# A change to a kernel

A Trainium2 kernel in raw Bass. Each change is traced through the code before it is run; then its result is given, and at the end why.

## The inputs

From the reference program:

~~~python
D_MODEL = 1024
BATCH = 1
SEQ = 512
DEPTH = 1
N_HEADS = 8
HEAD_DIM = 64
V_DIM = 2 * HEAD_DIM
ROPE_THETA = 10000.0
Q_BLOCK = 128
SSM_GROUP = 16
SSM_GROUPS = 32
SSM_WIDTH = SSM_GROUP * SSM_GROUPS
SSM_STATE = 64
DT_MIN = 0.001
DT_MAX = 0.1
D_FF = 2816
CONV_WIDTH = 3
EPS = 1e-6
QK_COLS = N_HEADS * 2 * HEAD_DIM
V_COLS = N_HEADS * V_DIM
GATE_COLS = 2 * D_MODEL
IN_COLS = 2 * QK_COLS + V_COLS + SSM_WIDTH + GATE_COLS
N_ATTN_HEADS = 8
ATTN_WIDTH = N_ATTN_HEADS * HEAD_DIM
DILATED_PATTERNS = ((128, 1), (512, 4), (2048, 16))
SPAN = 128
MAX_DILATION = 16
PAD_MULT = MAX_DILATION * SPAN
LRU_WIDTH = D_MODEL // 2
N_LRU_BLOCKS = 8
LRU_BLOCK = LRU_WIDTH // N_LRU_BLOCKS
CONV_WIDTH_2 = 4
LRU_C = 8.0
MIX_WIDTH = ATTN_WIDTH + LRU_WIDTH
IN_WIDTH = 3 * ATTN_WIDTH + 2 * LRU_WIDTH
D_FF_2 = 4 * D_MODEL
NORM_EPS = 1e-6
_drawn_inputs = setup_inputs
def setup_inputs(seed=0):
    out = dict(first_inputs(seed))
    for name, value in second_inputs(seed + 1).items():
        if name != "x":
            out[name + "_2"] = value
    return out
def setup_inputs(seed=0):
    import zlib
    import numpy as np
    out = dict(_drawn_inputs(seed))
    spreads = {}
    factors = {'q_norm_gain': 4.401,
     'k_norm_gain': 5.575,
     'lambda_q1': 64.0,
     'subln_gain': 3.762,
     'ssm_a_re': 64.0,
     'ssm_a_im': 32.296,
     'ssm_log_dt': 34.336,
     'ssm_b_re': 45.744,
     'ssm_b_im': 46.008,
     'ssm_c_re': 45.88,
     'ssm_c_im': 45.752,
     'b_glu': 49.986,
     'norm2_gain': 3.644,
     'conv_b': 3.052,
     'b_rgate_2': 64.0,
     'b_igate_2': 64.0,
     'mix_norm_pre_2': 7.285,
     'mix_norm_post_2': 8.0,
     'mlp_norm_pre_2': 8.0,
     'mlp_norm_post_2': 8.0,
     'conv_b_2': 8.0}
    for name, (base, spread) in spreads.items():
        noise = np.random.default_rng([zlib.crc32(name.encode()), seed]).standard_normal(out[name].shape)
        drawn = base * np.exp(spread * noise) if base else spread * noise
        out[name] = __import__('jax').numpy.asarray(drawn.astype(out[name].dtype))
    for name, factor in factors.items():
        out[name] = (out[name] * factor).astype(out[name].dtype)
    return out
~~~

## The kernel

This version passes the check below. Parts that the changes do not touch are left out, as marked.

~~~python
from contextlib import ExitStack
import concourse.bass as bass
from concourse import mybir
P = 128
T = 512
D = 1024
KT = D // P
HEADS = 8
QB = T // P
FF1 = 2816 // P
FF2 = 4096 // P
SSM_T = 512 // P
LANE_T = 2048 // P
PAIRS = 4
LRU_T = 512 // P
CHUNK = 8
EPS = 1e-6
LAM_INIT = 0.8 - 0.6
TWO_PI = 6.283185307179586
RING = 4
BIG = 12582912.0
F32 = mybir.dt.float32
F32R = mybir.dt.float32r
BF16 = mybir.dt.bfloat16
ALU = mybir.AluOpType
ACT = mybir.ActivationFunctionType
AX = mybir.AxisListType
C_ID, C_ONES, C_BLK, C_ROT, C_MULT, C_EPS, C_EPS64, C_HPI = 0, 128, 256, 384, 512, 1024, 1025, 1026
N_CONST = 1028
M_ID, M_TRI, M_UNI = 0, 128, 256
N_MASK = 256 + 512
PARAMS = {}
# ... lines 33 to 39 left out
N_PARAM = _at
def chunks_of(tiles):
    return [(a, min(a + CHUNK, tiles)) for a in range(0, tiles, CHUNK)]
def ffn_order(tiles):
    n = len(chunks_of(tiles))
    out = [("up", 0)]
    for c in range(1, n):
        out += [("up", c), ("down", c - 1)]
    return out + [("down", n - 1)]
# ... lines 49 to 67 left out
UNITS = unit_order()
UNIT = {name: n for n, name in enumerate(UNITS)}
TILE = {}
TILES_AFTER = []
_o = 0
for _n in UNITS:
    if _n[0] in ("glu", "ssm"):
        TILE[(_n[0], 2 * _n[1])] = _o
        TILE[(_n[0], 2 * _n[1] + 1)] = _o + 1
        _o += 2
    else:
        TILE[_n] = _o
        _o += 1
    TILES_AFTER.append(_o)
SPLIT = {}
_o = 0
# ... lines 84 to 87 left out
GR_AT = [[], [0], [1], [], [2, 3]]
SRC = {}
_o = 0
for _n, _w in (("norm1", 8), ("s", 4), ("mix", 8), ("norm2", 8), ("act", FF1), ("norm3", 8), ("rec", 4),
               ("act2", FF2)):
    SRC[_n] = _o
    _o += _w
(L_DT, L_Z, L_TH, L_N, L_R, L_MAG, L_TANH, L_S, L_C, L_SIN, L_CM1, L_COS, L_NR, L_NI, L_CR, L_CI,
 L_T1, L_T2, L_T3) = range(19)
L_POW = 19
GATES_FIRST, GATES_LAST = 3, 1
GATE_STEPS = (16 - GATES_FIRST - GATES_LAST) * KT // LANE_T
GATE_AT = [[GATES_FIRST + n for n in range(16 - GATES_FIRST - GATES_LAST) if (n * KT + KT - 1) // GATE_STEPS == t]
           for t in range(LANE_T)]
PI_1, PI_2, PI_3 = 6.28125, 0.0019350051879882812, 3.0199159795074593e-07
def aux_order():
    x, y, s = [("stat", 1), "lam"], [], []
    for t in range(LANE_T):
        x.append(("br", t))
        y.append(("bi", t))
    for h in range(HEADS + 2):
        g = h - 1
        if 0 <= g < HEADS:
            x.append(("vt", g))
            s += [("s", g, 0), ("s", g, 1)]
        if h >= 2:
            y.append(("pv", h - 2))
        if 0 <= g < HEADS:
            s += [("t", g, 0), ("t", g, 1)]
        if h < HEADS:
            x.append(("ssq_k", h))
            y.append(("rot_k", h))
        if h >= 2:
            x.append(("ssq_o", h - 2))
        if 0 <= g < HEADS:
            s += [("s", g, 2), ("s", g, 3)]
        if h < HEADS:
            x.append(("ssq_q", h))
            y.append(("rot_q", h))
        if 0 <= g < HEADS:
            s += [("t", g, 2), ("t", g, 3)]
    x += [("stat", 2), ("stat", 3)]
    for t in range(LRU_T):
        x.append(("rg", t))
        y.append(("ig", t))
    for j in range(PAIRS + 1):
        if j > 0:
            for i in (0, 2):
                s += [("p", j - 1, i), ("p", j - 1, i + 1), ("t2", j - 1, i), ("t2", j - 1, i + 1)]
            y.append(("pv2", j - 1))
        if j < PAIRS:
            x.append(("vt2", j))
    x += [("stat", n) for n in (4, 5, 6)]
    return x, y, s
EXPS = {name: n for n, name in enumerate(u for u in aux_order()[2] if u[0] in ("s", "p"))}
XUSE, YUSE, SUSE = ({name: n for n, name in enumerate(names)} for names in aux_order())
def build(nc, weights, x_dram, consts, rope, masks, params, ssm_b, ssm_c, lru_w, out):
    with ExitStack() as ctx:
        def sb(name, shape, dt=F32, scope=ctx):
            return scope.enter_context(nc.sbuf_tensor(name, shape, dt))
        def sem(name):
            return ctx.enter_context(nc.semaphore(name))
        w_raw = sb("w_raw", [P, RING, KT, P])
        w_hi = sb("w_hi", [P, RING, KT, P], F32R)
        w_lo = sb("w_lo", [P, RING, KT, P], F32R)
        x_hi = sb("x_hi", [P, KT, T], F32R)
        x_lo = sb("x_lo", [P, KT, T], F32R)
        cst = sb("cst", [P, N_CONST])
        msk = sb("msk", [P, N_MASK], BF16)
        prm = sb("prm", [P, N_PARAM])
        hid = sb("hid", [P, KT, T])
        nrm = sb("nrm", [P, 2, T])
        sqr = sb("sqr", [P, 2, T])
        rstd = sb("rstd", [P, T])
        lam_t = sb("lam_t", [P, 8])
        lcf = sb("lcf", [P, 8, LRU_T])
        with ExitStack() as first:
            gates = sb("gates", [P, 16, T], scope=first)
            y5 = sb("y5", [P, SSM_T, T], scope=first)
            with ExitStack() as s:
                b_in = sb("b_in", [P, SSM_T, 2, P], scope=s)
                c_out = sb("c_out", [P, 2, LANE_T * 32], scope=s)
                lane = sb("lane", [P, L_POW + 9, LANE_T], scope=s)
                powers = sb("powers", [P, 2, LANE_T, 64], scope=s)
                rot = sb("rot", [P, 3, 2, T], scope=s)
                rot_m = sb("rot_m", [P, 2, T // 2], scope=s)
                v_m = sb("v_m", [P, 2, T], scope=s)
                xs = sb("xs", [P, 2, 4, T], scope=s)
            with ExitStack() as s:
                rtab = sb("rtab", [P, 2, T], scope=s)
                kq_raw = sb("kq_raw", [P, 2, T], scope=s)
                kq_rs = sb("kq_rs", [P, 3, T], scope=s)
                rope_a = sb("rope_a", [P, 2, T], scope=s)
                kk = sb("kk", [P, 2, T], scope=s)
                qq = sb("qq", [P, 2, T], scope=s)
                v_raw = sb("v_raw", [P, T], scope=s)
                vv = sb("vv", [P, 2, QB, P], scope=s)
                pr = sb("pr", [P, 2, 2, T], scope=s)
                pa = sb("pa", [P, 2, T], scope=s)
                pt = sb("pt", [P, QB, T], scope=s)
                soft = sb("soft", [P, 2, 8], scope=s)
            mix_hi = sb("mix_hi", [P, KT, T], F32R, scope=first)
            mix_lo = sb("mix_lo", [P, KT, T], F32R, scope=first)
        with ExitStack() as s:
            act_hi = sb("act_hi", [P, 2, CHUNK, T], F32R, scope=s)
            act_lo = sb("act_lo", [P, 2, CHUNK, T], F32R, scope=s)
            cnv = sb("cnv", [P, 2, T], scope=s)
            hsrc = sb("hsrc", [P, 2, T], scope=s)
            cu = sb("cu", [P, 2, T], scope=s)
        acc = sb("acc", [P, KT, T])
        with ExitStack() as s:
            mx2_hi = sb("mx2_hi", [P, KT, T], F32R, scope=s)
            mx2_lo = sb("mx2_lo", [P, KT, T], F32R, scope=s)
            xc = sb("xc", [P, LRU_T, T], scope=s)
            tt = sb("tt", [P, LRU_T, T], scope=s)
            lru_b = sb("lru_b", [P, 2, LRU_T, P], scope=s)
            kk2 = sb("kk2", [P, 2, T], scope=s)
            qq2 = sb("qq2", [P, 2, T], scope=s)
            v_raw2 = sb("v_raw2", [P, T], scope=s)
            vv2 = sb("vv2", [P, QB, P], scope=s)
# ... lines 208 to 210 left out
        pt2 = acc[:, 4:8].rearrange("p (n c) (b q) -> p n c b q", c=2, q=P)
        with ExitStack() as s:
            act2_hi = sb("act2_hi", [P, 2, CHUNK, T], F32R, scope=s)
            act2_lo = sb("act2_lo", [P, 2, CHUNK, T], F32R, scope=s)
# ... lines 215 to 222 left out
        def mix(m):
            return gates[:, 8 + m]
        def psum(name, shape):
            return ctx.enter_context(nc.psum_tensor(name, shape, F32))
        pg = [psum(f"pg{b}", [P, T]) for b in range(2)]
        px, py = psum("px", [P, T]), psum("py", [P, T])
        ps = [psum(f"ps{b}", [P, 2, T]) for b in range(2)]
        w_landed = [sem(f"w_landed{s}") for s in range(RING)]
        hi_done, lo_done = sem("hi_done"), sem("lo_done")
        tile_done = sem("tile_done")
        pg_free = [sem(f"pg_free{b}") for b in range(2)]
        px_full, px_free = sem("px_full"), sem("px_free")
        py_full, py_free = sem("py_full"), sem("py_free")
        ps_full, ps_free = sem("ps_full"), [sem(f"ps_free{b}") for b in range(2)]
        src_done, xhi_done, xlo_done = sem("src_done"), sem("xhi_done"), sem("xlo_done")
        x_landed = [sem(f"x_landed{n}") for n in range(4)]
        m_landed = sem("m_landed")
        c_landed, p_landed, s_landed, r_landed, l_landed, x2_landed = (
            sem(n) for n in ("c_landed", "p_landed", "s_landed", "r_landed", "l_landed", "x2_landed"))
        stored = sem("stored")
        sq_done, sq_read, rstd_ready = sem("sq_done"), sem("sq_read"), sem("rstd_ready")
        sq5_read, gained = sem("sq5_read"), sem("gained")
        lane_act, lane_dve, lam_dve = sem("lane_act"), sem("lane_dve"), sem("lam_dve")
        tab_act, tab_dve = sem("tab_act"), sem("tab_dve")
        in_add, scanned = sem("in_add"), sem("scanned")
        out_mul, x_mul, y_mm, ya_free = sem("out_mul"), sem("x_mul"), sem("y_mm"), sem("ya_free")
        gelu_done = sem("gelu_done")
        act_c, dve_c = sem("act_c"), sem("dve_c")
        roped, maxed, combed, o_sq, o_done = (sem(n) for n in ("roped", "maxed", "combed", "o_sq", "o_done"))
        rs_k, rs_q, rs_o = sem("rs_k"), sem("rs_q"), sem("rs_o")
        cnv_act, silu_done, res_done, fin_done = sem("cnv_act"), sem("silu_done"), sem("res_done"), sem("fin_done")
        fin_mul, fin_pool = sem("fin_mul"), sem("fin_pool")
        xc_act, xc_done, la_done, tt_dve, tt_act, lru_h = (sem(n) for n in ("xc_act", "xc_done", "la_done", "tt_dve", "tt_act", "lru_h"))
        pv2_hi, cnv_done, gelu2_done, acc_done = sem("pv2_hi"), sem("cnv_done"), sem("gelu2_done"), sem("acc_done")
        ident = cst[:, C_ID:C_ID + P]
        ones = cst[:, C_ONES:C_ONES + P]
        block_ones = cst[:, C_BLK:C_BLK + P]
        rotate = cst[:, C_ROT:C_ROT + P]
        mult = cst[:, C_MULT:C_MULT + T]
        ident_b = msk[:, M_ID:M_ID + P]
        def par(name, i=0):
            a, w = PARAMS[name]
            return prm[:, a + i:a + i + 1]
        def pars(name):
            a, w = PARAMS[name]
            return prm[:, a:a + w]
        def cc(i):
            return cst[:, i:i + 1]
        def evacuated(eng, name):
            eng.wait_ge(pg_free[TILE[name] % 2], TILE[name] // 2 + 1)
        def px_read(eng, name):
            eng.wait_ge(px_free, XUSE[name] + 1)
        def py_read(eng, name):
            eng.wait_ge(py_free, YUSE[name] + 1)
        def ps_read(eng, name):
            eng.wait_ge(ps_free[SUSE[name] % 2], SUSE[name] // 2 + 1)
        def ps_ready(eng, name):
            eng.wait_ge(ps_full, SUSE[name] + 1)
            return ps[SUSE[name] % 2]
        block = ctx.enter_context(nc.Block())
        @block.sync
        def _(sp):
            for n in range(4):
                sp.dma_start(hid[:, 2 * n:2 * n + 2], x_dram[:, 2 * n:2 * n + 2]).then_inc(x_landed[n], 16)
            def weights_to(u):
                sp.dma_start(w_raw[:, u], weights[u].rearrange("p (k m) -> p k m", k=KT)).then_inc(w_landed[u], 16)
            sp.dma_start(cst[:], consts).then_inc(c_landed, 16)
            weights_to(0)
            sp.dma_start(prm[:], params).then_inc(p_landed, 16)
            weights_to(1)
            sp.dma_start(msk_raw, masks).then_inc(m_landed, 16)
            sp.dma_start(b_in[:], ssm_b).then_inc(s_landed, 16)
            sp.dma_start(c_in[:], ssm_c).then_inc(s_landed, 16)
            weights_to(2)
            weights_to(3)
            full = len(UNITS) // RING
            with sp.Fori(1, full) as r:
                for s in range(RING):
                    sp.wait_ge(lo_done, r * RING + (s + 1 - RING))
                    sp.dma_start(w_raw[:, s], weights[r * RING + s].rearrange("p (k m) -> p k m", k=KT))\
                        .then_inc(w_landed[s], 16)
            for u in range(full * RING, len(UNITS)):
                sp.wait_ge(lo_done, u + 1 - RING)
                sp.dma_start(w_raw[:, u % RING], weights[u].rearrange("p (k m) -> p k m", k=KT))\
                    .then_inc(w_landed[u % RING], 16)
            for k in range(KT):
                sp.wait_ge(fin_pool if k % 2 else fin_done, k // 2 + 1)
                sp.dma_start(out[:, k], hid[:, k]).then_inc(stored, 16)
            sp.wait_ge(stored, 16 * KT)
        @block.gpsimd
        def _(pool):
            def lo(u, s):
                pool.wait_ge(hi_done, u + 1)
                pool.tensor_tensor(w_lo[:, s], w_raw[:, s], w_hi[:, s].bitcast(F32), ALU.subtract)\
                    .then_inc(lo_done, 1)
            g0 = UNIT[("gate", 0)]
            u = g0 + GATES_FIRST + 2
            for v in range(u):
                lo(v, v % RING)
            for t in range(LANE_T):
                v = vz[:, t % 2]
                px_read(pool, ("br", t))
                py_read(pool, ("bi", t))
                pool.tensor_tensor(v[:, 0], v[:, 0], v_m[:, 0], ALU.add).then_inc(in_add, 1)
                pool.tensor_tensor(v[:, 1], v[:, 1], v_m[:, 1], ALU.subtract).then_inc(in_add, 1)
                for _ in GATE_AT[t]:
                    lo(u, u % RING)
                    u += 1
                pool.wait_ge(scanned, t + 1)
                if t >= 2:
                    pool.wait_ge(y_mm, t - 1)
                pool.tensor_tensor(xs[:, t % 2, 2], v[:, 0], rot[:, t % 3, 1], ALU.mult)
                pool.tensor_tensor(xs[:, t % 2, 3], v[:, 1], rot[:, t % 3, 0], ALU.mult).then_inc(x_mul, 1)
            while u % RING:
                lo(u, u % RING)
                u += 1
            full = len(UNITS) // RING
            with pool.Fori(u // RING, full) as r:
                for s in range(RING):
                    lo(r * RING + s, s)
            for u in range(full * RING, len(UNITS)):
                lo(u, u % RING)
            for m in range(1, KT, 2):
# ... lines 346 to 348 left out
        def _(pe):
            def tile(u, o, xh, xl, first_split=None, ks=range(KT), off=0, ahead_of=None):
                s, bank = u % RING, pg[o % 2]
                pe.wait_ge(lo_done, u + 1)
                if o >= 2:
                    pe.wait_ge(pg_free[o % 2], o // 2)
                ks = list(ks)
                for n, k in enumerate(ks):
                    if ahead_of is not None:
                        ahead_of(k)
                    if first_split is not None:
                        pe.wait_ge(xlo_done, first_split + n + 1)
                    wh, wl = w_hi[:, s, off + k, :], w_lo[:, s, off + k, :]
                    pe.matmul(bank[:], wh, xh(k), start=n == 0, stop=False)
                    pe.matmul(bank[:], wh, xl(k), start=False, stop=False)
                    last = pe.matmul(bank[:], wl, xh(k), start=False, stop=n == len(ks) - 1)
                last.then_inc(tile_done, 1)
            def named(name, xh, xl, **kw):
                tile(UNIT[name], TILE[name], xh, xl, **kw)
            def model(t_hi, t_lo):
                return (lambda k: t_hi[:, k]), (lambda k: t_lo[:, k])
            XH, XL = model(x_hi, x_lo)
            def x_use(name):
                if XUSE[name] > 0:
                    pe.wait_ge(px_free, XUSE[name])
            def y_use(name):
                if YUSE[name] > 0:
                    pe.wait_ge(py_free, YUSE[name])
            def s_use(name):
                n = SUSE[name]
                if n >= 2:
                    pe.wait_ge(ps_free[n % 2], n // 2)
                return ps[n % 2]
            def statistic(n):
                x_use(("stat", n))
                pe.wait_ge(sq_read, (KT - 2) * (n if n < 5 else n - 1))
                pe.matmul(px[:], ones, sq_sum[:], start=True, stop=False)
                pe.wait_ge(sq_done, KT * n)
                pe.matmul(px[:], ones, sqr[:, (KT - 1) % 2], start=False, stop=True).then_inc(px_full, 1)
            def stat5(k):
                if k == 0:
                    x_use(("stat", 5))
                pe.wait_ge(sq_done, KT * 4 + k + 1)
                pe.matmul(px[:], ones, sqr[:, k % 2], start=k == 0, stop=k == KT - 1)\
                    .then_inc(px_full if k == KT - 1 else sq5_read, 1)
# ... lines 394 to 396 left out
            pe.wait_ge(lam_dve, 1)
            pe.matmul(px[:, 0:2], ones, lam_t[:, 0:2], start=True, stop=True).then_inc(px_full, 1)
            for t in range(SSM_T):
                named(("u", t), XH, XL, first_split=SPLIT["norm1"] if t == 0 else None)
            def y_step(t):
                j, bank = t % 4, ps[(t // 4) % 2]
                if j == 0 and t >= 8:
                    pe.wait_ge(ya_free, t // 4 - 1)
                pe.wait_ge(out_mul, t + 1)
                pe.wait_ge(x_mul, t + 1)
                rows = bank[32 * j:32 * j + 32, 0, :]
                for n in range(4):
                    last = pe.matmul(rows, c_out[:, n // 2, 32 * t:32 * t + 32], xs[:, t % 2, n], start=n == 0, stop=n == 3)
                last.then_inc(y_mm, 1)
            for g in range(GATES_FIRST):
                named(("gate", g), XH, XL)
            def gate_step(n):
                name = ("gate", GATES_FIRST + n // KT)
                k, o, slot = n % KT, TILE[name], UNIT[name] % RING
                bank = pg[o % 2]
                if k == 0:
                    pe.wait_ge(lo_done, UNIT[name] + 1)
                    pe.wait_ge(pg_free[o % 2], o // 2)
                wh, wl = w_hi[:, slot, k, :], w_lo[:, slot, k, :]
# ... lines 421 to 425 left out
            def input_step(t):
                j = t % 4
                for c, (bank, use, full, name) in enumerate(((px, x_use, px_full, "br"),
                                                             (py, y_use, py_full, "bi"))):
                    use((name, t))
                    pe.matmul(bank[:], b_in[32 * j:32 * j + 32, t // 4, c, :], hid[32 * j:32 * j + 32, t // 4, :],
                              start=True, stop=True).then_inc(full, 1)
            pe.wait_ge(s_landed, 32)
            evacuated(pe, ("u", SSM_T - 1))
            evacuated(pe, ("u", SSM_T - 2))
            input_step(0)
            for t in range(LANE_T):
# ... lines 438 to 440 left out
                    input_step(t + 1)
                if t > 0:
                    y_step(t - 1)
            for g in range(16 - GATES_LAST, 16):
                named(("gate", g), XH, XL)
            y_step(LANE_T - 1)
            def scores(h, i):
                bank, w = s_use(("s", h, i)), P * (i + 1)
                if h == 0 and i == 0:
                    pe.wait_ge(ya_free, SSM_T)
                pe.wait_ge(roped, 2 * h + 2)
                for c in range(2):
                    r = slice(64 * c, 64 * c + 64)
                    pe.matmul(bank[:, c, 0:w], qq[r, h % 2, P * i:P * i + P], kk[r, h % 2, 0:w], start=True, stop=False)
                for c in range(2):
                    last = pe.matmul(bank[:, c, P * i:w], ident_b, msk[:, M_TRI:M_TRI + P], start=False, stop=True)
                last.then_inc(ps_full, 1)
            def turn(h, i):
                bank = s_use(("t", h, i))
                pe.wait_ge(combed, 4 * h + i + 1)
                for j in range(i + 1):
                    last = pe.transpose(bank[:, 0, P * j:P * j + P], pa[:, i % 2, P * j:P * j + P], ident)
                last.then_inc(ps_full, 1)
            def kq_sums(h, name, n):
                x_use(("ssq_" + name, h))
                evacuated(pe, (name, h))
                pe.matmul(px[:], block_ones, kq_sq[n], start=True, stop=True).then_inc(px_full, 1)
                y_use(("rot_" + name, h))
                pe.matmul(py[:], rotate, kq_raw[:, n], start=True, stop=True).then_inc(py_full, 1)
            def glu(m):
                tile(UNIT[("glu", m // 2)], TILE[("glu", m)], XH, XL, first_split=SPLIT["g"] if m == 0 else None,
                     ks=range(4), off=4 * (m % 2))
            for h in range(HEADS + 2):
                g = h - 1
                attends = 0 <= g < HEADS
                if h < HEADS:
                    named(("k", h), XH, XL)
                if attends:
                    x_use(("vt", g))
                    evacuated(pe, ("v", g))
                    for j in range(QB):
                        last = pe.transpose(px[:, P * j:P * j + P], v_raw[:, P * j:P * j + P], ident)
                    last.then_inc(px_full, 1)
                    scores(g, 0)
                    scores(g, 1)
                if h == HEADS + 1:
                    glu(2)
                if h >= 2:
                    y_use(("pv", h - 2))
                    px_read(pe, ("vt", h - 2))
                    ps_read(pe, ("t", h - 2, 2))
                    ps_read(pe, ("t", h - 2, 3))
                    for j in range(QB):
                        last = pe.matmul(py[:, P * j:T], vv[:, h % 2, j, :], pt[:, j, P * j:T],
                                         start=j == 0, stop=j == QB - 1)
                    last.then_inc(py_full, 1)
                if h < HEADS:
                    named(("q", h), XH, XL)
# ... lines 499 to 505 left out
                if h >= 2:
                    x_use(("ssq_o", h - 2))
                    pe.wait_ge(o_sq, h - 1)
                    pe.matmul(px[:], ones, kq_sq[2], start=True, stop=True).then_inc(px_full, 1)
                if attends:
                    scores(g, 2)
# ... lines 512 to 521 left out
            for m in range(KT):
                tile(UNIT[("ssm", m // 2)], TILE[("ssm", m)], lambda k: x_hi[:, 4 + k], lambda k: x_lo[:, 4 + k],
                     first_split=SPLIT["s"] if m == 0 else None, ks=range(4), off=4 * (m % 2))
            for m in range(KT):
                named(("attn", m), XH, XL, first_split=SPLIT["o"] if m == 0 else None)
            MH, ML = model(mix_hi, mix_lo)
# ... lines 528 to 530 left out
            def ffn(tiles, ups, down, split_in, split_act, hi, lo_, stat_n):
                order = ffn_order(tiles)
                for kind, c in order:
                    a, b = chunks_of(tiles)[c]
                    if kind == "up":
                        for i in range(a, b):
                            for n, up in enumerate(ups):
                                first = i == 0 and n == 0
                                named((up, i), XH, XL, first_split=SPLIT[split_in] if first else None,
                                      ahead_of=stat5 if first and stat_n == 6 else None)
                    else:
                        for m in range(KT):
# ... lines 543 to 546 left out
            def lru_gate(t):
                for c, (bank, use, full, name) in enumerate(((px, x_use, px_full, "rg"), (py, y_use, py_full, "ig"))):
                    use((name, t))
                    if c == 0:
                        pe.wait_ge(xc_done, 3 * t + 3)
                        pe.wait_ge(l_landed, 16)
                    pe.matmul(bank[:], lru_b[:, c, t], xc[:, t], start=True, stop=True).then_inc(full, 1)
            for t in range(LRU_T):
                named(("xr", t), XH, XL, first_split=SPLIT["norm3"] if t == 0 else None)
                if t > 0:
                    lru_gate(t - 1)
            def scores2(j, i):
                bank, w = s_use(("p", j, i)), P * (i + 1)
                for c in range(2):
                    r = slice(64 * c, 64 * c + 64)
                    pe.matmul(bank[:, c, 0:w], qq2[r, j % 2, P * i:P * i + P], kk2[r, j % 2, 0:w], start=True, stop=False)
                for c in range(2):
                    last = pe.matmul(bank[:, c, 0:w], ident_b, msk[:, M_UNI + T - w:M_UNI + T], start=False, stop=True)
                last.then_inc(ps_full, 1)
            def turn2(j, i):
                bank = s_use(("t2", j, i))
                pe.wait_ge(combed, 4 * (HEADS + j) + i + 1)
                for c in range(2):
                    for b in range(i + 1):
                        last = pe.transpose(bank[:, c, P * b:P * b + P], pr2[:, i % 2, c, P * b:P * b + P], ident)
                last.then_inc(ps_full, 1)
            def values2(j, i):
                if i == 0:
                    y_use(("pv2", j))
                ps_read(pe, ("t2", j, i))
                for c in range(2):
                    r = slice(64 * c, 64 * c + 64)
                    for b in range(i + 1):
                        last = pe.matmul(py[r, P * i:P * i + P], vv2[:, b, r], pt2[:, i % 2, c, b, :],
                                         start=b == 0, stop=b == i)
                if i == QB - 1:
                    last.then_inc(py_full, 1)
            for j in range(PAIRS + 1):
                g = j - 1
# ... lines 586 to 589 left out
                if g >= 0:
                    evacuated(pe, ("k2", g))
                    evacuated(pe, ("q2", g))
                    scores2(g, 0)
                    scores2(g, 1)
# ... lines 595 to 625 left out
            def last_pair(k):
                if k >= 4:
                    pe.wait_ge(xlo_done, SPLIT["rec"] + k - 3)
                if k == 3:
                    py_read(pe, ("pv2", PAIRS - 1))
# ... lines 631 to 635 left out
        def _(act):
            sent = {}
            def put(ins, s):
                ins.then_inc(s, 1)
                sent[s.name] = sent.get(s.name, 0) + 1
                return sent[s.name]
            def hi(u):
                if u >= len(UNITS):
                    return
                s = u % RING
                act.wait_ge(w_landed[s], 16 * (u // RING + 1))
                if u >= RING:
                    act.wait_ge(tile_done, TILES_AFTER[u - RING])
                put(act.activation(w_hi[:, s], w_raw[:, s], ACT.Copy), hi_done)
            def ahead(name):
                hi(UNIT[name] + RING - 1)
            def done(name):
                act.wait_ge(tile_done, TILE[name] + 1)
                return pg[TILE[name] % 2][:]
            def free(ins, name):
                ins.then_inc(pg_free[TILE[name] % 2], 1)
            def px_ready(name):
                act.wait_ge(px_full, XUSE[name] + 1)
            def py_ready(name):
                act.wait_ge(py_full, YUSE[name] + 1)
            def split_hi(group, k, dst, src):
                act.wait_ge(src_done, SRC[group] + k + 1)
                put(act.activation(dst, src, ACT.Copy), xhi_done)
            def square(n, k, src):
                if k >= 2 and n == 5:
                    act.wait_ge(sq5_read, k - 1)
                elif k >= 2:
                    act.wait_ge(sq_read, (KT - 2) * (n - 1 if n < 5 else n - 2) + max(1, k - 2))
                elif n > 1:
                    act.wait_ge(px_full, XUSE[("stat", n - 1)] + 1)
                put(act.activation(sqr[:, k % 2], src, ACT.Square), sq_done)
            def ln_and_exp():
                act.preload_act_table_set("natural_log_exp_and_others")
            def inverse_root(n, dst, power=-0.5):
                if n > 1:
                    ln_and_exp()
                px_ready(("stat", n))
                act.activation(dst[:], px[:], ACT.Ln, bias=cc(C_EPS), scale=1.0 / D).then_inc(px_free, 1)
                px_read(act, ("stat", n))
                put(act.activation(dst[:], dst[:], ACT.Exp, scale=power), rstd_ready)
# ... lines 681 to 709 left out
            def gate(g):
                ahead(("gate", g))
                free(act.activation(gates[:, g], done(("gate", g)), ACT.Sigmoid), ("gate", g))
            def power(n):
                return lane[:, L_POW + 3 * n]
# ... lines 715 to 741 left out
            act.wait_ge(ya_free, SSM_T)
            act.dma_start(rtab[:], rope).then_inc(r_landed, 16)
            for t in range(SSM_T):
                put(act.activation(y5[:, t], y5[:, t], ACT.Gelu_apprx_tanh), gelu_done)
            def exps(use, dst, w, i, negmax, sums):
                act.wait_ge(maxed, EXPS[use] + 1)
                bank = ps_ready(act, use)
                for c in range(2):
                    kw = {"accum_out": sums[:, i % 2, 2 + c:3 + c]} if sums is not None else {}
                    ins = act.activation(dst[:, c, 0:w], bank[:, c, 0:w], ACT.Exp, bias=negmax[:, i % 2, c:c + 1], **kw)
                    ins.then_inc(ps_free[SUSE[use] % 2] if c else act_c, 1)
            def exps1(h, i):
                if 4 * h + i >= 2:
                    act.wait_ge(combed, 4 * h + i - 1)
                exps(("s", h, i), pr[:, i % 2], P * (i + 1), i, soft, soft)
            def turned(h, i):
                w = P * (i + 1)
                bank = ps_ready(act, ("t", h, i))
                act.activation(pt[:, 0:i + 1, P * i:w], bank[:, 0, 0:w].rearrange("p (j q) -> p j q", q=P), ACT.Copy)\
                    .then_inc(ps_free[SUSE[("t", h, i)] % 2], 1)
            def kq_out(h, name, n, gain):
                ahead((name, h))
                a = done((name, h))
                if h > 0:
                    act.wait_ge(roped, 2 * h - 1 + n)
                act.activation(kq_sq[n], a, ACT.Square)
                free(act.activation(kq_raw[:, n], a, ACT.Copy, scale=par(gain)), (name, h))
            def head_root(use, n, eps, scale, ready):
                px_ready(use)
                act.activation(kq_rs[:, n], px[:], ACT.Ln, bias=cc(eps), scale=scale).then_inc(px_free, 1)
                px_read(act, use)
                put(act.activation(kq_rs[:, n], kq_rs[:, n], ACT.Exp, scale=-0.5), ready)
            def glu(m):
                if m % 2 == 0:
                    ahead(("glu", m // 2))
                a = done(("glu", m))
                if m >= 2:
                    act.wait_ge(src_done, SRC["s"] + m - 1)
                free(act.activation(sqr[:, m % 2], a, ACT.Sigmoid, bias=par("b_glu", m)), ("glu", m))
            ln_and_exp()
            for h in range(HEADS + 2):
# ... lines 783 to 798 left out
                if h >= 2:
                    py_ready(("pv", h - 2))
                    put(act.activation(kq_sq[2], py[:], ACT.Square), o_sq)
                    act.activation(hid[:, h - 2], py[:], ACT.Copy).then_inc(py_free, 1)
                if h < HEADS:
                    kq_out(h, "q", 1, "qg")
# ... lines 805 to 875 left out
            def lru_gate(t):
                px_ready(("rg", t))
                act.activation(ra[:, t], px[:], ACT.Sigmoid, bias=par("b_r", t)).then_inc(px_free, 1)
                py_ready(("ig", t))
                act.activation(ii[:, t], py[:], ACT.Sigmoid, bias=par("b_i", t)).then_inc(py_free, 1)
            for t in range(LRU_T):
                ahead(("xr", t))
# ... lines 883 to 887 left out
            def turned2(j, i):
                w = P * (i + 1)
                bank = ps_ready(act, ("t2", j, i))
                act.activation(pt2[:, i % 2, :, 0:i + 1, :], bank[:, :, 0:w].rearrange("p c (b q) -> p c b q", q=P), ACT.Copy)\
                    .then_inc(ps_free[SUSE[("t2", j, i)] % 2], 1)
            def exps2(j, i):
                n = 4 * j + i
                if n >= 2:
                    ps_ready(act, ("t2", (n - 2) // 4, (n - 2) % 4))
                exps(("p", j, i), pr2[:, i % 2], P * (i + 1), i, soft2, None)
# ... lines 898 to 975 left out
        def _(dve):
            sent = {}
            def put(ins, s):
                ins.then_inc(s, 1)
                sent[s.name] = sent.get(s.name, 0) + 1
                dve.wait_ge(s, sent[s.name])
            def link(ins):
                put(ins, dve_c)
            def done(name):
                dve.wait_ge(tile_done, TILE[name] + 1)
                return pg[TILE[name] % 2][:]
            def free(ins, name):
                ins.then_inc(pg_free[TILE[name] % 2], 1)
                evacuated(dve, name)
            def tt_(out_, a, b, op=ALU.mult):
                return dve.tensor_tensor(out_, a, b, op)
            def stt(out_, a, s, b, op0=ALU.mult, op1=ALU.mult):
                return dve.scalar_tensor_tensor(out_, a, s, b, op0, op1)
            def ts(out_, a, s1, op0, s2=None, op1=ALU.bypass):
                return dve.tensor_scalar(out_, a, s1, s2, op0, op1)
            def split_lo(n, dst, src, hi_):
                dve.wait_ge(xhi_done, n + 1)
                put(tt_(dst, src, hi_.bitcast(F32), ALU.subtract), xlo_done)
            def root_ready(n):
                dve.wait_ge(rstd_ready, n)
            def add_squares(n, k):
                if 1 <= k < KT - 1:
                    dve.wait_ge(sq_done, KT * (n - 1) + k + 1)
                    put(tt_(sq_sum[:], sqr[:, 0] if k == 1 else sq_sum[:], sqr[:, k % 2], ALU.add), sq_read)
            def scaled(group, m, gain, last=KT - 1):
                put(ts(nrm[:, m % 2], hid[:, m], par(gain, m), ALU.mult), src_done)
                for k in ([m - 1] if m > 0 else []) + ([m] if m == last else []):
                    split_lo(SPLIT[group] + k, x_lo[:, k], nrm[:, k % 2], x_hi[:, k])
# ... lines 1009 to 1022 left out
            def L(i):
                return lane[:, i]
# ... lines 1025 to 1040 left out
            dve.wait_ge(lane_act, 4)
            link(ts(lcf[:, 2], lcf[:, 1], 2.0, ALU.add))
            link(dve.reciprocal(lcf[:, 2], lcf[:, 2]))
            link(tt_(lcf[:, 2], lcf[:, 2], lcf[:, 1]))
            link(tt_(lcf[:, 3], lcf[:, 2], lcf[:, 2]))
            link(ts(lcf[:, 4], lcf[:, 3], 1.0 / 17, ALU.mult))
            for n in (15, 13, 11, 9, 7, 5, 3):
                link(stt(lcf[:, 4], lcf[:, 4], 1.0 / n, lcf[:, 3], ALU.add, ALU.mult))
            link(stt(lcf[:, 4], lcf[:, 4], 1.0, lcf[:, 2], ALU.add, ALU.mult))
            link(ts(lcf[:, 5], pars("lru"), -1.0, ALU.mult, 0.0, ALU.max))
            link(stt(lcf[:, 5], lcf[:, 4], 2.0, lcf[:, 5], ALU.mult, ALU.add))
            link(ts(lcf[:, 6], lcf[:, 5], 8.0, ALU.mult))
            link(ts(lcf[:, 7], lcf[:, 5], -8.0, ALU.mult))
            dve.wait_ge(lane_act, 6)
            link(tt_(L(L_T1), L(L_S), L(L_C)))
            link(ts(L(L_SIN), L(L_T1), 2.0, ALU.mult))
            link(tt_(L(L_T2), L(L_S), L(L_S)))
            link(ts(L(L_CM1), L(L_T2), -2.0, ALU.mult))
            link(ts(L(L_COS), L(L_CM1), 1.0, ALU.add))
            link(stt(L(L_T1), L(L_MAG), 1.0, L(L_TANH), ALU.add, ALU.mult))
            link(tt_(L(L_T1), L(L_T1), L(L_COS)))
# ... lines 1062 to 1076 left out
            def wide(i):
                return lane[:, i, :].rearrange("p (t o) -> p t o", o=1).broadcast_to([P, LANE_T, 32])
            def c3(a):
                return a.rearrange("p (t c) -> p t c", c=32)
# ... lines 1081 to 1091 left out
            for k in range(8):
# ... lines 1093 to 1095 left out
                    def pw(i):
                        return lane[:, i, :].rearrange("p (t o) -> p t o", o=1).broadcast_to([P, LANE_T, n])
# ... lines 1098 to 1111 left out
                tt_(L(qc), L(qc), L(L_T3), ALU.subtract)
                link(ts(L(qn), L(qn), 2.0, ALU.mult))
                if k >= 5:
                    link(ts(L(qn + 1), L(qn), -1.0, ALU.mult))
                pc, pn = qc, qn
            put(dve.tensor_copy(L(L_T3), L(pc)), lane_dve)
            def table(t, n):
                w = 64 << n
                row = L_POW + 3 * n
                r = rot[:, t % 3]
                old = powers[:, :, t] if n == 0 else r[:, :, 0:w]
                dve.wait_ge(tab_act, 4 * t + n + 2)
                stt(r[:, 0, w:2 * w], old[:, 1], lane[:, row + 2, t:t + 1], rot_m[:, 0, 0:w], ALU.mult, ALU.add)
                put(stt(r[:, 1, w:2 * w], old[:, 0], lane[:, row + 1, t:t + 1], rot_m[:, 1, 0:w], ALU.mult, ALU.add), tab_dve)
            def channels_out(k):
                dve.wait_ge(y_mm, 4 * k + 4)
                put(stt(y5[:, k], hid[:, k], par("ssm_d", k), ps[k % 2][:, 0, :], ALU.mult, ALU.add), ya_free)
            for n in range(3):
                table(0, n)
            for t in range(LANE_T + 1):
                v = vz[:, t % 2]
                if t < LANE_T:
# ... lines 1134 to 1138 left out
                    tt_(v_m[:, 1], px[:], si).then_inc(px_free, 1)
                    dve.wait_ge(py_full, YUSE[("bi", t)] + 1)
                    tt_(v_m[:, 0], py[:], si)
                    tt_(v[:, 1], py[:], co).then_inc(py_free, 1)
                if t + 1 < LANE_T:
                    table(t + 1, 0)
# ... lines 1145 to 1157 left out
                    put(dve.tensor_tensor_scan(v[:, 1], mag, v[:, 1], 0.0, ALU.mult, ALU.add), scanned)
                if t + 1 < LANE_T:
                    table(t + 1, 2)
                if t % 4 == 1 and t > 1:
                    channels_out(t // 4 - 1)
            channels_out(SSM_T - 1)
            def maximum(use, w, i, s):
                bank = ps_ready(dve, use)
                put(dve.tensor_reduce(s[:, i % 2, 0:2], bank[:, :, 0:w], AX.X, ALU.max, negate=True), maxed)
            def combine(h, i):
                w, s = P * (i + 1), soft[:, i % 2]
                ps_read(dve, ("s", h, i))
                link(dve.reciprocal(s[:, 4:6], s[:, 2:4]))
                link(ts(s[:, 5:6], s[:, 5:6], lam_t[:, 5:6], ALU.mult))
                link(ts(pr[:, i % 2, 1, 0:w], pr[:, i % 2, 1, 0:w], s[:, 5:6], ALU.mult))
                n = 4 * h + i
                if n >= 2:
                    ps_ready(dve, ("t", (n - 2) // 4, (n - 2) % 4))
                put(stt(pa[:, i % 2, 0:w], pr[:, i % 2, 0, 0:w], s[:, 4:5], pr[:, i % 2, 1, 0:w], ALU.mult, ALU.add), combed)
            def turned(h, i):
                w = P * (i + 1)
                bank = ps_ready(dve, ("t", h, i))
                dve.tensor_copy(pt[:, 0:i + 1, P * i:w], bank[:, 0, 0:w].rearrange("p (j q) -> p j q", q=P))\
                    .then_inc(ps_free[SUSE[("t", h, i)] % 2], 1)
                ps_read(dve, ("t", h, i))
            def rope_step(h, name, n, ready, dst):
                evacuated(dve, (name, h))
                tt_(rope_a[:, 0], kq_raw[:, n], rtab[:, 0])
                dve.wait_ge(py_full, YUSE[("rot_" + name, h)] + 1)
                tt_(rope_a[:, 1], py[:], rtab[:, 1]).then_inc(py_free, 1)
                py_read(dve, ("rot_" + name, h))
                link(tt_(rope_a[:, 0], rope_a[:, 0], rope_a[:, 1], ALU.add))
                dve.wait_ge(ready, h + 1)
                put(tt_(dst[:, h % 2], rope_a[:, 0], kq_rs[:, n]), roped)
            dve.wait_ge(r_landed, 16)
            for h in range(HEADS + 2):
                g = h - 1
                attends = 0 <= g < HEADS
                if attends:
                    maximum(("s", g, 0), P, 0, soft)
                    maximum(("s", g, 1), 2 * P, 1, soft)
                    combine(g, 0)
                    combine(g, 1)
                if h == HEADS:
                    for t in range(SSM_T):
                        split_lo(SPLIT["g"] + t, x_lo[:, t], y5[:, t], x_hi[:, t])
                if h == HEADS + 1:
                    for m in range(SSM_T):
                        evacuated(dve, ("glu", m))
                        put(tt_(y5[:, m], y5[:, m], sqr[:, m % 2]), src_done)
                    for m in range(SSM_T):
                        split_lo(SPLIT["s"] + m, x_lo[:, 4 + m], y5[:, m], x_hi[:, 4 + m])
                if attends:
                    turned(g, 1)
                if h >= 2:
                    py_read(dve, ("pv", h - 2))
                    dve.wait_ge(rs_o, h - 1)
                    put(stt(hid[:, h - 2], hid[:, h - 2], lam_t[:, 6:7], kq_rs[:, 2]), o_done)
                if attends:
                    maximum(("s", g, 2), 3 * P, 2, soft)
                    maximum(("s", g, 3), 4 * P, 3, soft)
                if h < HEADS:
                    rope_step(h, "k", 0, rs_k, kk)
# ... lines 1221 to 1231 left out
            for m in range(KT + 1):
                if m < KT:
                    free(tt_(nrm[:, m % 2], done(("attn", m)), gates[:, m]), ("attn", m))
                    evacuated(dve, ("attn", m))
                    put(tt_(mix(m), mix(m), nrm[:, m % 2], ALU.add), src_done)
                if m > 0:
# ... lines 1238 to 1245 left out
            for kind, c in order:
# ... lines 1247 to 1262 left out
                else:
                    for m in range(KT):
                        if c > 0:
                            evacuated(dve, ("down", c - 1, m))
                        free(tt_(hid[:, m], hid[:, m], done(("down", c, m)), ALU.add), ("down", c, m))
                        if (kind, c) == order[-1]:
# ... lines 1269 to 1277 left out
            def lru_factor(t):
                dve.wait_ge(la_done, t + 1)
                link(tt_(nrm[:, t % 2], ra[:, t], ra[:, t]))
                put(stt(tt[:, t], nrm[:, t % 2], 1.0, tt[:, t], ALU.add, ALU.mult), tt_dve)
                py_read(dve, ("ig", t))
                link(tt_(ii[:, t], ii[:, t], xc[:, t]))
            def recurrence(t):
                dve.wait_ge(tt_act, t + 1)
                link(tt_(ii[:, t], ii[:, t], tt[:, t]))
                put(dve.tensor_tensor_scan(xc[:, t], ra[:, t], ii[:, t], 0.0, ALU.mult, ALU.add), lru_h)
# ... lines 1288 to 1298 left out
            def combine2(j, i):
                w, s = P * (i + 1), soft2[:, i % 2]
                ps_read(dve, ("p", j, i))
                for c in range(2):
                    link(dve.tensor_tensor_reduce(pr2[:, i % 2, c, 0:w], pr2[:, i % 2, c, 0:w], mult[:, T - w:T], 1.0, 0.0,
                                                  ALU.mult, ALU.add, s[:, 2 + c:3 + c]))
                link(dve.reciprocal(s[:, 4:6], s[:, 2:4]))
                ts(pr2[:, i % 2, 0, 0:w], pr2[:, i % 2, 0, 0:w], s[:, 4:5], ALU.mult)
                put(ts(pr2[:, i % 2, 1, 0:w], pr2[:, i % 2, 1, 0:w], s[:, 5:6], ALU.mult), combed)
            def turned2(j, i):
                w = P * (i + 1)
                bank = ps_ready(dve, ("t2", j, i))
                dve.tensor_copy(pt2[:, i % 2, :, 0:i + 1, :], bank[:, :, 0:w].rearrange("p c (b q) -> p c b q", q=P))\
                    .then_inc(ps_free[SUSE[("t2", j, i)] % 2], 1)
                ps_read(dve, ("t2", j, i))
            def gr_out(t):
                free(tt_(sqr[:, t % 2], done(("gr", t)), rstd[:]), ("gr", t))
            for j in range(1, PAIRS + 1):
# ... lines 1317 to 1346 left out
                if g >= 0:
                    dve.wait_ge(pv2_hi, g + 1)
                    tt_(mx2_lo[:, g], py[:], mx2_hi[:, g].bitcast(F32), ALU.subtract).then_inc(py_free, 1)
                    py_read(dve, ("pv2", g))
            for m in range(KT):
# ... lines 1352 to 1383 left out
    def tiles(w, m):
        return w[:, m * P:(m + 1) * P].reshape(-1, P, P).transpose(1, 0, 2)
# ... lines 1386 to 1406 left out
def _constants():
# ... lines 1408 to 1428 left out
    rope = np.stack([np.tile(np.cos(ang.astype(np.float64)), (4, 1)), np.tile(np.sin(ang.astype(np.float64)), (4, 1))], axis=1)
    return c, m, rope.astype(np.float32)
def _parameters(i):
    import numpy as np
    def cols(a):
        return np.asarray(a).reshape(-1, P).T
    def lanes(a):
        return np.asarray(a).reshape(LANE_T, P).T
# ... lines 1437 to 1439 left out
    parts = {
# ... lines 1441 to 1443 left out
        "qg": cols(np.tile(i["q_norm_gain"][0], 2)), "kg": cols(np.tile(i["k_norm_gain"][0], 2)),
# ... lines 1445 to 1468 left out
def kernel(**inputs):
# ... lines 1470 to 1480 left out
    args = [nc.dram_tensor(n, a.shape, mybir.dt.from_np(a.dtype), kind="ExternalInput").ap() for n, a in arrays.items()]
    args.append(nc.dram_tensor("out", (P, KT, T), F32, kind="ExternalOutput").ap())
# ... lines 1483 to 1486 left out
~~~

## The check

Each version is built for the chip and then run in the instruction-level simulator with its race detector on. The run must end, and the outputs must be finite and agree with the reference within bounds. A version can fail by a data race, a semaphore race, a deadlock, NaN or inf, wrong values, a read of memory that it has not written, or a refusal by the build. The simulator fills memory that was never written with NaN and refuses most reads of bytes that still belong to an earlier tile. The race detector takes semaphore waits and drains, with what follows from them, as order. Queue order serves between TensorE's matmuls and transposes, except in the row-tile case below; on another engine it does not order a compute instruction's write after an earlier compute instruction's read, whatever the distance. It also counts as data races, when nothing orders them, two engines on one PSUM bank and 32-partition quadrant, reads included; two matmuls from different row tiles of one tiling mode into one bank and quadrant; and two Pool instructions in which different Q7 cores both read or both write the same 16 partitions, the cores being counted from each operand's start partition. A wait on an engine's compute instruction covers its earlier compute instructions. Most reads of SBUF or PSUM bytes last written under another tensor's name are refused, padding included.

## Change 1, to the kernel above

~~~diff
--- before.py
+++ after.py
@@ -116,14 +116,12 @@
             s += [("t", g, 0), ("t", g, 1)]
         if h < HEADS:
             x.append(("ssq_k", h))
-            y.append(("rot_k", h))
         if h >= 2:
             x.append(("ssq_o", h - 2))
         if 0 <= g < HEADS:
             s += [("s", g, 2), ("s", g, 3)]
         if h < HEADS:
             x.append(("ssq_q", h))
-            y.append(("rot_q", h))
         if 0 <= g < HEADS:
             s += [("t", g, 2), ("t", g, 3)]
     x += [("stat", 2), ("stat", 3)]
@@ -177,7 +175,8 @@
                 rtab = sb("rtab", [P, 2, T], scope=s)
                 kq_raw = sb("kq_raw", [P, 2, T], scope=s)
                 kq_rs = sb("kq_rs", [P, 3, T], scope=s)
-                rope_a = sb("rope_a", [P, 2, T], scope=s)
+                rope_a = sb("rope_a", [P, T], scope=s)
+                kq_rot = sb("kq_rot", [P, 2, T], scope=s)
                 kk = sb("kk", [P, 2, T], scope=s)
                 qq = sb("qq", [P, 2, T], scope=s)
                 v_raw = sb("v_raw", [P, T], scope=s)
@@ -248,6 +247,7 @@
         out_mul, x_mul, y_mm, ya_free = sem("out_mul"), sem("x_mul"), sem("y_mm"), sem("ya_free")
         gelu_done = sem("gelu_done")
         act_c, dve_c = sem("act_c"), sem("dve_c")
+        turned_half = sem("turned_half")
         roped, maxed, combed, o_sq, o_done = (sem(n) for n in ("roped", "maxed", "combed", "o_sq", "o_done"))
         rs_k, rs_q, rs_o = sem("rs_k"), sem("rs_q"), sem("rs_o")
         cnv_act, silu_done, res_done, fin_done = sem("cnv_act"), sem("silu_done"), sem("res_done"), sem("fin_done")
@@ -295,16 +295,37 @@
             sp.dma_start(c_in[:], ssm_c).then_inc(s_landed, 16)
             weights_to(2)
             weights_to(3)
-            full = len(UNITS) // RING
-            with sp.Fori(1, full) as r:
-                for s in range(RING):
-                    sp.wait_ge(lo_done, r * RING + (s + 1 - RING))
-                    sp.dma_start(w_raw[:, s], weights[r * RING + s].rearrange("p (k m) -> p k m", k=KT))\
-                        .then_inc(w_landed[s], 16)
-            for u in range(full * RING, len(UNITS)):
+            def next_weights(u):
                 sp.wait_ge(lo_done, u + 1 - RING)
                 sp.dma_start(w_raw[:, u % RING], weights[u].rearrange("p (k m) -> p k m", k=KT))\
                     .then_inc(w_landed[u % RING], 16)
+            def weights_range(first, end):
+                inner, outer = -(-first // RING), end // RING
+                for u in range(first, inner * RING):
+                    next_weights(u)
+                with sp.Fori(inner, outer) as r:
+                    for s in range(RING):
+                        sp.wait_ge(lo_done, r * RING + (s + 1 - RING))
+                        sp.dma_start(w_raw[:, s], weights[r * RING + s].rearrange("p (k m) -> p k m", k=KT))\
+                            .then_inc(w_landed[s], 16)
+                for u in range(outer * RING, end):
+                    next_weights(u)
+            def swap_halves(h, name, n):
+                evacuated(sp, (name, h))
+                if h > 0:
+                    sp.wait_ge(roped, 2 * h + n - 1)
+                for b in range(0, P, 64):
+                    sp.dma_start(kq_rot[b:b + 32, n], kq_raw[b + 32:b + 64, n]).then_inc(turned_half, 16)
+                    sp.dma_start(kq_rot[b + 32:b + 64, n], kq_raw[b:b + 32, n]).then_inc(turned_half, 16)
+            ahead = 2 * RING - 1
+            weights_range(RING, UNIT[("k", 0)] + ahead)
+            for h in range(HEADS):
+                next_weights(UNIT[("k", h)] + ahead)
+                swap_halves(h, "k", 0)
+                next_weights(UNIT[("q", h)] + ahead)
+                swap_halves(h, "q", 1)
+                next_weights(UNIT[("v", h)] + ahead)
+            weights_range(UNIT[("v", HEADS - 1)] + ahead + 1, len(UNITS))
             for k in range(KT):
                 sp.wait_ge(fin_pool if k % 2 else fin_done, k // 2 + 1)
                 sp.dma_start(out[:, k], hid[:, k]).then_inc(stored, 16)
@@ -465,8 +486,6 @@
                 x_use(("ssq_" + name, h))
                 evacuated(pe, (name, h))
                 pe.matmul(px[:], block_ones, kq_sq[n], start=True, stop=True).then_inc(px_full, 1)
-                y_use(("rot_" + name, h))
-                pe.matmul(py[:], rotate, kq_raw[:, n], start=True, stop=True).then_inc(py_full, 1)
             def glu(m):
                 tile(UNIT[("glu", m // 2)], TILE[("glu", m)], XH, XL, first_split=SPLIT["g"] if m == 0 else None,
                      ks=range(4), off=4 * (m % 2))
@@ -1182,14 +1201,15 @@
                 ps_read(dve, ("t", h, i))
             def rope_step(h, name, n, ready, dst):
                 evacuated(dve, (name, h))
-                tt_(rope_a[:, 0], kq_raw[:, n], rtab[:, 0])
-                dve.wait_ge(py_full, YUSE[("rot_" + name, h)] + 1)
-                tt_(rope_a[:, 1], py[:], rtab[:, 1]).then_inc(py_free, 1)
-                py_read(dve, ("rot_" + name, h))
-                link(tt_(rope_a[:, 0], rope_a[:, 0], rope_a[:, 1], ALU.add))
+                tt_(rope_a[:], kq_raw[:, n], rtab[:, 0])
+                dve.wait_ge(turned_half, 64 * (2 * h + n + 1))
+                link(tt_(kq_rot[:, n], kq_rot[:, n], rtab[:, 1]))
+                link(tt_(rope_a[:], rope_a[:], kq_rot[:, n], ALU.add))
                 dve.wait_ge(ready, h + 1)
-                put(tt_(dst[:, h % 2], rope_a[:, 0], kq_rs[:, n]), roped)
+                put(tt_(dst[:, h % 2], rope_a[:], kq_rs[:, n]), roped)
             dve.wait_ge(r_landed, 16)
+            ts(rtab[0:32, 1], rtab[0:32, 1], -1.0, ALU.mult)
+            link(ts(rtab[64:96, 1], rtab[64:96, 1], -1.0, ALU.mult))
             for h in range(HEADS + 2):
                 g = h - 1
                 attends = 0 <= g < HEADS
~~~

### Trace

1. Hunks, in order.
 - `aux_order`: the `rot_k` and `rot_q` entries leave `y`, so `YUSE` renumbers.
 - SBUF: `rope_a` shrinks from [P,2,T] to [P,T], and `kq_rot` [P,2,T] is new.
 - Semaphore `turned_half` is new.
 - SP: the weight loop is cut into `weights_range`, `next_weights` and `swap_halves`, which issues four DMAs from `kq_raw` to `kq_rot`.
 - PE: the `rotate` matmul into `py` goes.
 - DVE: `rope_step` reads `kq_rot`, and `rtab[...,1]` gets a sign flip.

2. Is `YUSE` still consistent? PE no longer fills `py` for rot, and DVE no longer frees it. What remains is `bi`, `pv`, `ig` and `pv2`, each with one `py_full` and one `py_free`. For h=2, `y_use(("pv", 0))` waits for the free of `("bi", 15)`; later ones wait for the free of the preceding `pv`, by ACT's Copy `.then_inc(py_free, 1)`. Counts and order agree.

3. Does the new tensor fit? The scope changes by +4096 − 2048 = +2048 bytes per partition. Its members are rtab 4096, kq_raw 4096, kq_rs 6144, rope_a 2048, kq_rot 4096, kk 4096, qq 4096, v_raw 2048, vv 4096, pr 8192, pa 4096, pt 8192 and soft 64, giving 55360. Below it lie w_* 49152, x_* 32768, cst 4112, msk 1536, hid 16384, nrm and sqr 8192, rstd 2048, lam_t and lcf 160, gates 32768 and y5 8192, giving 155312. Together that is 210672 plus `prm`. Against about 212,800 (about 208 KiB), roughly 2,100 bytes remain, so about 530 columns of `prm` fit. `PARAMS` is partly left out. The visible uses (norm gains of 8, conv and lane columns) suggest a few hundred columns, so a refusal is unlikely but not excluded by printed lines.

4. Which older bytes does `kq_rot` cover? It begins 16384 bytes into the scope, over the end of `powers` and the start of `rot`. The first DMA into it follows `evacuated(sp, ("k", 0))`, which ACT increments after `act.wait_ge(ya_free, SSM_T)`. That `ya_free` comes after `y_mm` of every lane tile, which comes after `x_mul` and `out_mul`. Pool's `rot` reads precede `x_mul`, and DVE's table work precedes its last `channels_out`. Ordered.

5. Is all of `kq_rot` written under its own name? With b = 0 and 64, destinations are rows 0–31, 32–63, 64–95 and 96–127, each [32,512] for plane n. Sources are the opposite 32 rows. Coverage is full, and the partition dimension is dim 0 on both sides, which suits a DMA.

6. Is the sign right? The DVE negates the sine on rows 0–31 and 64–95, giving −x[i+32] in the first half and +x[i−32] in the second. That is the half-split rotation, and the rope table tiled four times over 32 rows fits it. `rotate` itself is in `_constants`, left out. The first `ts` has no increment, but the `link` on the second covers it. `dve.wait_ge(r_landed, 16)` precedes both.

7. Can the weight order deadlock SP? Let U = `UNIT[("k", h)]`. `next_weights(U+7)` waits for `lo_done >= U+4`, the split of unit U+3. ACT issues the `hi` copy for that in `ahead(("k", h))` before `done(("k", h))`, so that copy precedes the evacuation the swap waits for, and Pool's `lo`, which raises `lo_done`, waits only for it. The same holds for q and v. Units U+4 to U+6 have been issued already, so PE has enough ahead. The swap for k at h=1 waits for `roped >= 1`, which head 0 gives without later weights. No cycle is visible. The scheme needs k, q, v to be consecutive units; `unit_order` is left out.

8. Reuse of `kq_rot` and `kq_raw`: swap (k,h) waits `roped >= 2h-1`, the rope of (k,h−1). Swap (q,h) waits `roped >= 2h`, the rope of (q,h−1). ACT's next write of `kq_raw[:, n]` waits `roped >= 2h-1+n`, so the old DMA reads are covered only if DVE's own wait on `turned_half` really means that its four DMAs landed. That condition needs its own step.

9. What can meet `dve.wait_ge(turned_half, 64 * (2 * h + n + 1))`? Both planes increment one semaphore. For h=0, k: four DMAs give 4×16 = 64 and DVE waits for 64. For h=0, q: four more give up to 128. Is q's issue held until DVE has passed the 64? SP runs `swap_halves(0, "k", 0)`, then `next_weights(UNIT[("q", 0)]+7)`, then `evacuated(sp, ("q", 0))`. At h=0 the `roped` wait is skipped. SP never waits for the k DMAs to finish.

10. Could the evacuation of (q,0) imply that rope (k,0) is past? PE's `named(("q", 0))` follows `named(("k", 0))`, and its printed waits are on `lo_done` and `pg_free`. ACT's `kq_out(0, "q", ...)` has no `roped` wait at h=0. DVE's k rope waits independently. Nothing printed makes q's evacuation depend on `roped >= 1`. Some surrounding lines on PE and ACT are left out, but to close this they would have to wait on that rope.

11. A middle trip, h=3. The k wait is 64×7 = 448, the q wait 512. Swap (q,3) waits `roped >= 6`, which is rope (q,2). Rope (k,3) would be `roped` 7 and is not asked for. So q's four DMAs can be in flight together with k's four. At h=7 the k wait is 960, and the same overlap exists against q's 1024.

12. Does issue on one SP queue settle it? The Trainium skill's DMA page says completion is not FIFO per issuing engine: each participating engine adds its own +1, and two in-flight DMAs sharing a semaphore can let a wait pass before the first has landed. A [32,512] copy uses 16 engines. With k's increments at 60, one engine lagging through all four DMAs, four early completions from q make 64. DVE then reads `kq_rot[:, 0]` rows still being written. The wait at 64 can thus be met by different increments, a fault of the semaphore first, with a data race on `kq_rot` as its consequence.

13. The q wait at 128 for h=0: the next k swap (h=1) waits `roped >= 1`, only the k rope, so its DMAs may also overlap q's of head 0. The same fault repeats in each pair. The four DMAs of one swap sharing a semaphore are fine, since the full 64 would be awaited.

14. Remaining DVE work: `link(tt_(kq_rot...))` is waited before the add, and its wait also covers the earlier `rope_a` write. The previous `rope_a` reader was waited through `put(..., roped)`. In-place operands start at partition 0 in SBUF, legal for VectorE.

15. Weighing. Space, coverage, sign and weight flow close or lean towards closing. The shared `turned_half` stands: waits at 64, 128, 192 and so on can be met by a mix of two swaps, and no printed line orders the second swap's increments after the first wait. The forecast is a semaphore race, with a data race on `kq_rot` as the next likeliest label.

Verdict before the run: it fails with a semaphore race (chance of passing: 8 in 100).

### Result

The version failed with a semaphore race.

~~~text
SemaphoreRace: DVE (I-10493) waits for semaphore $150 turned_half >= 64, which can be met by SP (I-119) (incremented it to 16), SP (I-120) (incremented it to 32), SP (I-121) (incremented it to 48), SP (I-122) (incremented it to 64) and also by SP (I-122) (incremented it to 64), SP (I-126) (incremented it to 80), SP (I-127) (incremented it to 96), SP (I-128) (incremented it to 112): on hardware the wait may pass after either.
~~~

## Trying a fix

Steps 9 and 12 found it: `turned_half >= 64` is the DVE wait for k of head 0, met by I-119 to I-122, or by I-122 with I-126 to I-128, which belong to the q swap. Each plane needs its own count, which keeps the two swaps overlapped.

~~~diff
--- before.py
+++ after.py
@@ -248,5 +248,5 @@
         gelu_done = sem("gelu_done")
         act_c, dve_c = sem("act_c"), sem("dve_c")
-        turned_half = sem("turned_half")
+        turned_half = [sem(f"turned_half{n}") for n in range(2)]
         roped, maxed, combed, o_sq, o_done = (sem(n) for n in ("roped", "maxed", "combed", "o_sq", "o_done"))
         rs_k, rs_q, rs_o = sem("rs_k"), sem("rs_q"), sem("rs_o")
@@ -316,6 +316,6 @@
                     sp.wait_ge(roped, 2 * h + n - 1)
                 for b in range(0, P, 64):
-                    sp.dma_start(kq_rot[b:b + 32, n], kq_raw[b + 32:b + 64, n]).then_inc(turned_half, 16)
-                    sp.dma_start(kq_rot[b + 32:b + 64, n], kq_raw[b:b + 32, n]).then_inc(turned_half, 16)
+                    sp.dma_start(kq_rot[b:b + 32, n], kq_raw[b + 32:b + 64, n]).then_inc(turned_half[n], 16)
+                    sp.dma_start(kq_rot[b + 32:b + 64, n], kq_raw[b:b + 32, n]).then_inc(turned_half[n], 16)
             ahead = 2 * RING - 1
             weights_range(RING, UNIT[("k", 0)] + ahead)
@@ -1203,5 +1203,5 @@
                 evacuated(dve, (name, h))
                 tt_(rope_a[:], kq_raw[:, n], rtab[:, 0])
-                dve.wait_ge(turned_half, 64 * (2 * h + n + 1))
+                dve.wait_ge(turned_half[n], 64 * (h + 1))
                 link(tt_(kq_rot[:, n], kq_rot[:, n], rtab[:, 1]))
                 link(tt_(rope_a[:], rope_a[:], kq_rot[:, n], ALU.add))
~~~

Each plane adds 64 per head. Its next swap waits for `roped >= 2 * h + n - 1`, which follows the DVE wait for 64 * h on that plane, so no later increment can stand in. One semaphore is added and no SBUF. What remains is a fault hidden behind the first: the left-out `unit_order` against the split weight loop, or an ordering that the removed `py` uses gave. The printed `maxed` and `roped` waits seem to replace it, so passing is likely. Chance of passing: 87 in 100.

The patched version passed the check.

The run confirms the repair: `turned_half[n]` gives each plane its own count, and `64 * (h + 1)` needs all four copies of that head. The patch cures the fault and gives up nothing, since the k and q swaps may still overlap. The forecast's doubts about `unit_order` and the removed `py` uses rested on left-out lines, and the check raised neither. The patched version was not run on a chip.

## Why change 1 failed

The rule is in the message and in the Trainium skill's DMA page: completion is not FIFO per issuing engine, and in-flight DMAs that share a semaphore can fill each other's count. Before the change each rotation was a matmul into `py`, whose next fill `y_use` held until the last was freed.

A chip can be harmed: the page records stale reads on trn2 from a shared semaphore, and here DVE could read `kq_rot[:, 0]` before it has landed.

The trace in hindsight. The forecast was right. Steps 9 and 10 decided it, and both hold. Step 12's count recomputes: four copies at 15 of 16 engines give 60, and four early q completions give 64; the message shows the coarser form, whole copies of 16. Step 11's 448, 512, 960 and 1024 also hold.

The result settles step 3's open space doubt, since a program was built, and the patched version has the same tensors. It also shows that the lines left out around step 10 do not order the two swaps. Steps 6 and 7 leaned on left-out lines, `rotate` and `unit_order`; the patched version keeps both choices and passes. The data race on `kq_rot` named as a consequence goes with the same repair. Step 13's later overlaps are not named in the message; the split count closes them too.

To carry over. When a change issues several groups of DMAs on one semaphore with rising thresholds, check that each group is issued only after the wait on the group before it has passed, or after all the increments which that wait counts are known to have arrived; order on the issuing queue gives neither.
